# A change to a kernel

A Trainium2 kernel in raw Bass. Each change is traced through the code before it is run; then its result is given, and at the end why.

## The inputs

From the reference program:

~~~python
D_MODEL = 1024
BATCH = 1
SEQ = 1024
DEPTH = 1
HEAD_DIM = 64
ATTN_GROUPS = ((128, 1), (512, 4), (2048, 16))
HEADS_PER_GROUP = 4
N_ATTN_HEADS = HEADS_PER_GROUP * len(ATTN_GROUPS)
ATTN_WIDTH = N_ATTN_HEADS * HEAD_DIM
ATTN_OUT_WIDTH = HEADS_PER_GROUP * HEAD_DIM
LRU_WIDTH = D_MODEL
LRU_BLOCKS = 16
LRU_BLOCK_WIDTH = LRU_WIDTH // LRU_BLOCKS
LRU_C = 8.0
CONV_WIDTH = 4
N_EXPERTS = 16
CAPACITY_FACTOR = 2
EXPERT_FF = 2 * D_MODEL
ROPE_THETA = 10000.0
NORM_EPS = 1e-6
NEG_INF = -1e30
IN_WIDTH = 3 * ATTN_WIDTH + 2 * LRU_WIDTH + 2 * D_MODEL
IN_SPLITS = (ATTN_WIDTH, 2 * ATTN_WIDTH, 3 * ATTN_WIDTH, 3 * ATTN_WIDTH + LRU_WIDTH,
             3 * ATTN_WIDTH + 2 * LRU_WIDTH, 3 * ATTN_WIDTH + 2 * LRU_WIDTH + D_MODEL)
kernel_name = 'hybrid_dilated_attn_rglru_ec_moe_block'
~~~

The reference program's inputs, by name, type and shape:

~~~text
x: float32 [1, 1024, 1024]
c: float32 [1, 1024]
positions: int32 [1, 1024]
w_ada: float32 [1, 1024, 6144]
b_ada: float32 [1, 6144]
norm1_w: float32 [1, 1024]
w_in: float32 [1, 1024, 6400]
q_norm_w: float32 [1, 12, 64]
k_norm_w: float32 [1, 12, 64]
conv_w: float32 [1, 4, 1, 1024]
conv_b: float32 [1, 1024]
lru_w_a: float32 [1, 2, 16, 64, 64]
lru_b_a: float32 [1, 2, 1024]
lru_w_x: float32 [1, 2, 16, 64, 64]
lru_b_x: float32 [1, 2, 1024]
lru_lambda: float32 [1, 2, 1024]
w_attn_branch: float32 [1, 256, 1024]
w_lru_branch: float32 [1, 1024, 1024]
w_out: float32 [1, 1024, 1024]
norm2_w: float32 [1, 1024]
w_router: float32 [1, 1024, 16]
w_gate: float32 [1, 16, 1024, 2048]
w_up: float32 [1, 16, 1024, 2048]
w_down: float32 [1, 16, 2048, 1024]
~~~

## The kernel

This version passes the check below. Parts that the changes do not touch are left out, as marked.

~~~python
from contextlib import ExitStack
import numpy as np
import concourse.bass as bass
from concourse import mybir
P = 128
F32 = mybir.dt.float32
F32R = mybir.dt.float32r
I32 = mybir.dt.int32
U32 = mybir.dt.uint32
ALU = mybir.AluOpType
ACT = mybir.ActivationFunctionType
AX = mybir.AxisListType
D = 1024
T = 1024
KC = D // P
TT = T // P
HALF = 512
HD = 64
GROUPS = 3
ROWS = 32
# ... lines 21 to 28 left out
UNIT = 256
RAW = 3
# ... lines 31 to 39 left out
C_ID = 0
C_ONE = C_ID + P
C_SEL = C_ONE + 1
# ... lines 43 to 47 left out
C_EPS = C_FREQ + 1
C_PI2 = C_EPS + 1
C_END = C_PI2 + 1
A_C, A_N1, A_N2, A_QN, A_KN, A_BADA = 0, 8, 16, 24, 30, 36
# ... lines 52 to 54 left out
def constants():
# ... lines 56 to 60 left out
    half = HD // 2
# ... lines 62 to 77 left out
def fetch_plan():
    plan = [("ada", u, "dve") for u in range(8)]
    ada = lambda u: ("ada", u, "dve")
# ... lines 81 to 89 left out
class Build:
    def __init__(self, nc, ctx, dram):
        self.nc, self.ctx, self.dram = nc, ctx, dram
        self.plan = fetch_plan()
        self.order = {(k, n): u for u, (k, n, _) in enumerate(self.plan)}
# ... lines 95 to 98 left out
        for kind, n, reader in self.plan:
# ... lines 100 to 104 left out
        self.raw_in = [self.sem(f"raw_in{s}") for s in range(RAW)]
# ... lines 106 to 111 left out
        self.issued = 0
# ... lines 113 to 116 left out
    def sb(self, name, shape, dt=F32, ctx=None):
        return (ctx or self.ctx).enter_context(self.nc.sbuf_tensor(name, shape, dt))
    def ps(self, name, shape, ctx):
        return ctx.enter_context(self.nc.psum_tensor(name, shape, F32))
    def sem(self, name):
        return self.ctx.enter_context(self.nc.semaphore(name))
    def source(self, kind, n):
        d = self.dram
        w_in = d["w_in"][0].rearrange("(c p) n -> p c n", p=P)
        rows = lambda w: w.rearrange("(c p) n -> p c n", p=P)
        cols = lambda w, start: w[:, :, start:start + UNIT]
        if kind == "ada":
            return cols(rows(d["w_ada"][0]), n * UNIT)
        if kind == "qk":
            return cols(w_in, (IN_Q if n < 3 else IN_K) + (n % 3) * UNIT)
        if kind == "xy":
            return [w_in[:, :, start + n * P:start + (n + 1) * P] for start in (IN_XR, IN_YR)]
        if kind in ("v", "ga", "gl"):
            start = {"v": IN_V, "ga": IN_GA, "gl": IN_GL}[kind]
            return cols(w_in, start + n * UNIT)
        if kind == "lru":
            return cols(rows(d["w_lru_branch"][0]), n * UNIT)
        if kind == "attn":
            return cols(rows(d["w_attn_branch"][0]), n * UNIT)
        return rows(d["w_out"][0])[:, 2 * n:2 * n + 2, :]
    def unit(self, kind, n):
        s = self.order[(kind, n)] % RAW
        if kind == "out":
            return self.raw[:, s, :].rearrange("p (c n) -> p c n", c=2)
# ... lines 146 to 153 stand in the diff
                group, count = self.freed_by[u - RAW]
                if group == "ada":
                    sp.wait_ge(self.ada_read, count)
                elif k == "out" and self.plan[u - RAW][0] == "out":
                    sp.wait_ge(self.out_read, 1)
                elif group == "split":
                    sp.wait_ge(self.split_ready, 2 * count)
                else:
                    sp.wait_ge(self.raw_pe, count)
            if k == "xy":
                for i, src in enumerate(self.source(k, m)):
                    sp.dma_start(self.item(k, m, i), src).then_inc(self.raw_in[u % RAW], 16)
            else:
                sp.dma_start(self.unit(k, m), self.source(k, m)).then_inc(self.raw_in[u % RAW], 16)
            self.issued += 1
    def arrived(self, eng, kind, n):
        u = self.order[(kind, n)]
        fetches = sum(2 if k == "xy" else 1 for k, _, _ in self.plan[u % RAW:u + 1:RAW])
        eng.wait_ge(self.raw_in[u % RAW], 16 * fetches)
# ... lines 173 to 188 left out
    def split_high(self, act, kind, n, i):
        k = self.items[(kind, n)] + i
        self.arrived(act, kind, n)
        if k >= 2:
            act.wait_ge(self.pair_done, k - 1)
        self.nc.scalar.activation(self.shaped(self.hi, kind, k % 2), self.item(kind, n, i),
                                  ACT.Copy).then_inc(self.hi_ready, 1)
    def split_low(self, dve, kind, n, i):
        k = self.items[(kind, n)] + i
        dve.wait_ge(self.hi_ready, k + 1)
        self.nc.vector.tensor_tensor(self.shaped(self.lo, kind, k % 2), self.item(kind, n, i),
                                     self.shaped(self.hi, kind, k % 2).bitcast(F32),
                                     ALU.subtract).then_inc(self.split_ready, 1)
    def project(self, out2, kind, n, i, moving_hi, moving_lo):
        k = self.items[(kind, n)] + i
        self.nc.tensor.wait_ge(self.split_ready, k + 1)
        whi, wlo = (self.shaped(r, kind, k % 2) for r in (self.hi, self.lo))
        for half in range(2):
            cols = slice(half * HALF, (half + 1) * HALF)
            for c in range(KC):
                for w, a in ((whi, moving_hi), (whi, moving_lo), (wlo, moving_hi)):
                    last = self.nc.tensor.matmul(out2[:, cols], w[:, c, :], a[:, c, cols],
                                                 start=(c == 0 and w is whi and a is moving_hi),
                                                 stop=(c == KC - 1 and w is wlo))
        last.then_inc(self.pair_done, 1)
        return last
class Chain:
    def __init__(self, eng, sem):
        self.eng, self.sem, self.n = eng, sem, 0
# ... lines 218 to 221 left out
def ada_unit(b, dve, chain, u, acc, acc_free, cact):
    b.arrived(dve, "ada", u)
    if u >= 2:
        dve.wait_ge(acc_free, u - 1)
    w = b.unit("ada", u)
    a = acc[:, u % 2, :]
    chain(b.nc.vector.tensor_scalar(a, w[:, 0, :], cact[:, 0:1], None, ALU.mult))
    for c in range(1, KC):
        ins = b.nc.vector.scalar_tensor_tensor(out=a, in0=w[:, c, :], scalar=cact[:, c:c + 1], in1=a,
                                               op0=ALU.mult, op1=ALU.add)
        if c < KC - 1:
            chain(ins)
    ins.then_inc(b.ada_read, 1)
def ada_sum(b, pe, u, acc, acc_free, ps_mod, ones_col):
    pe.wait_ge(b.ada_read, u + 1)
    for i in range(2):
        last = b.nc.tensor.matmul(ps_mod[:, 2 * u + i:2 * u + i + 1], acc[:, u % 2, i * P:(i + 1) * P],
                                  ones_col, start=True, stop=True)
    last.then_inc(acc_free, 1)
def stage_norm(b, g):
# ... lines 242 to 251 stand in the diff
        x = b.sb("x_tok", [P, TT, D], ctx=ctx)
        scratch = b.sb("square_scratch", [P, D], ctx=ctx)
# ... lines 254 to 260 stand in the diff
        const, par_a, par_b, mod, cact, acc = g.const, g.par_a, g.par_b, g.mod, g.cact, g.acc
        x_dram = d["x"][0].rearrange("(t p) n -> p t n", p=P)
# ... lines 263 to 272 stand in the diff
            rows = lambda ap: ap.rearrange("(r p) -> r p", p=P)
            parts = [(rows_a, A_C, d["c"][0]), (rows_a, A_N1, d["norm1_w"][0]), (rows_a, A_N2, d["norm2_w"][0]),
                     (rows_a, A_QN, d["q_norm_w"][0].rearrange("h n -> (h n)")),
                     (rows_a, A_KN, d["k_norm_w"][0].rearrange("h n -> (h n)")),
                     (rows_a, A_BADA, d["b_ada"][0]),
                     (rows_b, B_CW, d["conv_w"][0].rearrange("w o n -> (w o n)")), (rows_b, B_CB, d["conv_b"][0]),
                     (rows_b, B_BA, d["lru_b_a"][0].rearrange("w n -> (w n)")),
                     (rows_b, B_BX, d["lru_b_x"][0].rearrange("w n -> (w n)")),
# ... lines 281 to 289 stand in the diff
                if t:
# ... lines 291 to 343 stand in the diff
            for u in range(8):
                ada_sum(b, pe, u, acc, g.acc_free, ps_mod, const[:, C_ONE:C_ONE + 1])
# ... lines 346 to 352 stand in the diff
                    last = nc.tensor.transpose(ps_x[:, j % 4, i * P:(i + 1) * P], x[:, t, c * P:(c + 1) * P],
                                               const[:, C_ID:C_ID + P])
                last.then_inc(xt_ps, 1)
def stage_qkv(b, g):
    nc, d = b.nc, b.dram
    n_qk = 2 * QK_CHUNKS
    n_heads = 2 * n_qk
    n_v = GROUPS * TT
    with ExitStack() as ctx:
# ... lines 362 to 364 left out
        std_ready, inverted, rstd_hi, rstd_lo = b.sem("qk_std"), b.sem("qk_rstd"), b.sem("rstd_hi"), b.sem("rstd_lo")
        spread_ps, normalised = b.sem("spread_ps"), b.sem("qk_normalised")
        v_ps, v_read, link, mod_ready = b.sem("v_ps"), b.sem("v_read"), b.sem("qkv_link"), b.sem("mod_ready")
        rot = b.sb("rotated", [P, T], ctx=ctx)
        rstd = rot[0:ROWS, :]
# ... lines 370 to 376 left out
        ps_a = b.ps("ps_proj", [P, 4, HALF], ctx)
        ps_s = b.ps("ps_headsums", [P, 2, HALF], ctx)
        ps_r = b.ps("ps_rot", [P, HALF], ctx)
        ps_mod = b.ps("ps_mod1", [P, HALF], ctx)
        const, par_a, mod, cact, acc = g.const, g.par_a, g.mod, g.cact, g.acc
        proj_out = lambda j: ps_a[:, 2 * (j % 2):2 * (j % 2) + 2, :].rearrange("p a n -> p (a n)")
        spread = [ps_r[:, :], ps_s[:, 0, :], ps_s[:, 1, :]]
        lag = 6
        item = lambda j: b.items[("qk", j // 2)] + j % 2
        place = lambda j: (g.q if j < QK_CHUNKS else g.k)[:, j % QK_CHUNKS, :]
        halves = [slice(0, HALF), slice(HALF, T)]
        block = ctx.enter_context(nc.Block())
        @block.sync
        def _(sp):
            sp.dma_start(pos[:, :], d["positions"].to_broadcast([P, T])).then_inc(pos_in, 16)
            b.fetch_until(sp, "v", 2)
# ... lines 393 to 400 stand in the diff
                                         [ROWS, n_heads, HD]), ACT.Copy).then_inc(rstd_hi, 1)
            act.wait_ge(folded, 1)
            nc.scalar.activation(sin[:, :], angle[:, :], ACT.Sin).then_inc(trig, 1)
            nc.scalar.activation(cos[:, :], angle[:, :], ACT.Abs).then_inc(trig, 1)
            act.wait_ge(trig, 2)
            nc.scalar.activation(cos[:, :], cos[:, :], ACT.Sin, scale=-1.0,
                                 bias=const[:, C_PI2:C_PI2 + 1]).then_inc(trig, 1)
            for j in range(n_qk):
                act.wait_ge(b.pair_done, item(j) + 1)
# ... lines 410 to 415 left out
                nc.scalar.activation(raw_qk[:, j % 2, :], proj_out(j), ACT.Identity,
                                     scale=par_a[:, w:w + 1]).then_inc(sq_ready, 1)
                if j + 2 < n_qk:
                    b.split_high(act, "qk", (j + 2) // 2, j % 2)
                else:
                    b.split_high(act, "v", 0, j % 2)
            act.wait_ge(rotated, n_qk)
            act.wait_ge(sum_done, n_qk)
            nc.scalar.activation(rstd[:, :], ps_s[0:ROWS, :, :].rearrange("p a n -> p (a n)"), ACT.Sqrt,
                                 bias=const[0:ROWS, C_EPS:C_EPS + 1]).then_inc(std_ready, 1)
            act.wait_ge(rotated, n_qk)
            for at in range(n_v):
                act.wait_ge(v_ps, at + 1)
                nc.scalar.activation(g.v[:, at // TT, at % TT, :], ps_a[:, at % 4, 0:UNIT], ACT.Copy).then_inc(v_read, 1)
                if at == lag - 4:
                    act.wait_ge(inverted, 1)
                    nc.scalar.activation(r_split[0:ROWS, :], rstd[:, :], ACT.Copy).then_inc(rstd_hi, 1)
                if at % TT == TT - 1 and at < n_v - 1:
                    for i in range(2):
                        b.split_high(act, "v", at // TT + 1, i)
# ... lines 436 to 443 stand in the diff
            c3 = two_pi - c1 - c2
            magic = 1.5 * 2 ** 23
            dve.wait_ge(pos_in, 16)
            chain(nc.vector.tensor_copy(angle[:, :], pos[:, :]))
            chain(nc.vector.tensor_scalar(angle[:, :], angle[:, :], const[:, C_FREQ:C_FREQ + 1], None, ALU.mult))
            chain(nc.vector.tensor_scalar(turns[:, :], angle[:, :], 1 / two_pi, magic, ALU.mult, ALU.add))
            chain(nc.vector.tensor_scalar(turns[:, :], turns[:, :], magic, None, ALU.subtract))
            for part in (c1, c2, c3):
                chain(nc.vector.scalar_tensor_tensor(out=angle[:, :], in0=turns[:, :], scalar=-part,
                                                     in1=angle[:, :], op0=ALU.mult, op1=ALU.add))
# ... lines 454 to 457 left out
            def rotate(j):
# ... lines 459 to 461 left out
                for h in range(2):
                    dve.wait_ge(rot_ps, 2 * j + h + 1)
                    nc.vector.tensor_tensor(rot[:, halves[h]], ps_r[:, :], sin[:, halves[h]], ALU.mult).then_inc(rot_read, 1)
                chain(nc.vector.tensor_tensor(raw, raw, cos[:, :], ALU.mult))
                dve.wait_ge(rot_read, 2 * j + 2)
                nc.vector.tensor_tensor(place(j), rot[:, :], raw, ALU.add).then_inc(rotated, 1)
# ... lines 468 to 476 left out
            dve.wait_ge(std_ready, 1)
            nc.vector.reciprocal(rstd[:, :], rstd[:, :]).then_inc(inverted, 1)
            dve.wait_ge(rstd_hi, 3)
            nc.vector.tensor_tensor(r_split[ROWS:2 * ROWS, :], rstd[:, :], r_split[0:ROWS, :].bitcast(F32), ALU.subtract).then_inc(rstd_lo, 1)
            dve.wait_ge(rotated, n_qk)
            for at in range(n_v + lag):
                m = at - lag
                if m >= 0:
                    j, h = divmod(m, 2)
                    dve.wait_ge(spread_ps, m + 1)
                    qk = place(j)[:, halves[h]]
                    nc.vector.tensor_tensor(qk, qk, spread[m % 3], ALU.mult).then_inc(normalised, 1)
# ... lines 489 to 495 left out
            dve.wait_ge(g.acc_free, 24)
            chain(nc.vector.tensor_tensor(mod[:, 16:48], ps_mod[:, 16:48], par_a[:, A_BADA + 16:A_BADA + 48],
                                          ALU.add))
            nc.vector.scalar_tensor_tensor(out=mod[:, 32:40], in0=mod[:, 32:40], scalar=1.0,
                                           in1=par_a[:, A_N2:A_N2 + 8], op0=ALU.add,
                                           op1=ALU.mult).then_inc(mod_ready, 1)
        @block.tensor
        def _(pe):
            def rotation(j):
# ... lines 505 to 510 left out
                at = C_SEL + ROWS - 2 - 2 * j
# ... lines 512 to 534 left out
            for at in range(n_v):
# ... lines 536 to 538 left out
                if at >= 4:
                    pe.wait_ge(v_read, at - 3)
# ... lines 541 to 551 left out
                if t == TT - 1:
                    pe.wait_ge(v_ps, at + 1)
# ... lines 554 to 562 left out
def stage_attention(b, g):
# ... lines 564 to 566 left out
    with ExitStack() as ctx:
# ... lines 568 to 577 left out
        const = g.const
# ... lines 579 to 588 left out
        def _(pe):
            def scores(u):
# ... lines 591 to 593 left out
                for group in range(GROUPS):
                    q = classes(heads(g.q, group, s))[:, c, i * P:(i + 1) * P]
                    k = heads(g.k, group, s)
                    if group == 0:
                        at = 384 * i
# ... lines 599 to 604 left out
            def transpose(u):
                pe.wait_ge(p_ready, u + 1)
                if u:
                    pe.wait_ge(t_read_act, u)
                    pe.wait_ge(t_read_dve, u)
                if u >= 5 and u % 4 == 1:
                    attn_out(u // 4 - 1)
                for n in range(KEYS // P):
                    last = nc.tensor.transpose(flat_t[:, n * P:(n + 1) * P], prob[:, u % 2, n * P:(n + 1) * P], ident)
                last.then_inc(t_ps, 1)
# ... lines 615 to 642 left out
        def _(act):
            def evacuate(u):
# ... lines 645 to 647 left out
                nc.scalar.activation(prob_t[:, 0:HALF], ps_t[:, 0, :], ACT.Copy).then_inc(t_read_act, 1)
# ... lines 649 to 658 left out
        def _(dve):
            chain = Chain(dve, link)
            def maximum(u):
# ... lines 662 to 679 left out
                nc.vector.tensor_scalar(st[:, 3:4], st[:, 2:3], -1.0, None, ALU.mult).then_inc(max_ready, 1)
# ... lines 681 to 684 left out
            def evacuate(u):
# ... lines 686 to 690 left out
                nc.vector.tensor_copy(prob_t[:, HALF:KEYS], flat_t[:, HALF:KEYS]).then_inc(t_read_dve, 1)
            def normalise(u):
# ... lines 693 to 696 left out
                nc.vector.tensor_scalar(attn[:, tile % 2, s * HD:(s + 1) * HD], ps_o[:, u % 2, 0:HD],
                                        st[:, 5:6], None, ALU.mult).then_inc(o_read, 1)
# ... lines 699 to 709 left out
def stage_lru(b, g):
    nc, d = b.nc, b.dram
    with ExitStack() as ctx:
        names = ["gate_in", "wg_hi", "wg_lo", "zeroed", "conv_done", "xc_hi", "xc_lo", "gates_f", "gates_b",
                 "tanh_f", "tanh_b", "a2_f", "a2_b", "z_f", "z_b", "ix_f", "ix_b", "sqrt_f", "sqrt_b", "u_f", "u_b",
                 "scan_f", "lru_done", "gelu_done", "lam_exp", "decay"]
        sem = {n: b.sem("lru_" + n) for n in names}
        link_dve, link_act = b.sem("lru_link_dve"), b.sem("lru_link_act")
        wg = g.acc[:, :, :].rearrange("p a (w n) -> p (a w) n", n=P)
        wg_hi, wg_lo = b.sb("wg_hi", [P, 4, P], F32R, ctx), b.sb("wg_lo", [P, 4, P], F32R, ctx)
        xc = b.sb("xc", [P, 2, T], ctx=ctx)
        xc_hi, xc_lo = b.sb("xc_hi", [P, T], F32R, ctx), b.sb("xc_lo", [P, T], F32R, ctx)
        recur, inp = b.sb("tanh_r", [P, 2, T], ctx=ctx), b.sb("tanh_i", [P, 2, T], ctx=ctx)
# ... lines 723 to 729 stand in the diff
        col = lambda at: par[:, at:at + 1]
        item = lambda j, i: b.items[("xy", j)] + i
        F, B = 0, 1
        block = ctx.enter_context(nc.Block())
        @block.sync
        def _(sp):
            b.fetch_until(sp, "xy", KC - 1)
        @block.gpsimd
        def _(pool):
# ... lines 739 to 749 left out
        def _(act):
            link = Chain(act, link_act)
            def gate_weights(j):
# ... lines 753 to 755 left out
                nc.scalar.activation(wg_hi[:, :, :], wg[:, :, :], ACT.Copy).then_inc(sem["wg_hi"], 1)
            def conv_high(j):
                act.wait_ge(sem["conv_done"], j + 1)
                if j:
                    act.wait_ge(sem["gates_b"], j)
                nc.scalar.activation(xc_hi[:, :], xc[:, j % 2, :], ACT.Copy).then_inc(sem["xc_hi"], 1)
            def gelu(j):
                act.wait_ge(b.pair_done, item(j, 1) + 1)
                nc.scalar.activation(g.lru_t[:, j, :], flat(ps_y), ACT.Gelu_apprx_tanh).then_inc(sem["gelu_done"], 1)
            def direction(j, way, gates, tanh, z_done, u_done, last_read, a2_done):
# ... lines 766 to 769 left out
                nc.scalar.activation(recur[:, way, :], flat(ps_ga), ACT.Tanh, scale=0.5,
                                     bias=half_bias[:, k:k + 1]).then_inc(sem[tanh], 1)
                if j:
                    act.wait_ge(sem[last_read], j)
                nc.scalar.activation(inp[:, way, :], flat(ps_gx), ACT.Tanh, scale=0.5,
                                     bias=half_bias[:, 16 + k:17 + k]).then_inc(sem[tanh], 1)
                act.wait_ge(sem[tanh], 2 * j + 1)
                link(nc.scalar.activation(decay[:, way, :], recur[:, way, :], ACT.Exp, scale=c4[:, k:k + 1],
                                          bias=c4[:, k:k + 1]))
                link(nc.scalar.activation(root[:, way, :], recur[:, way, :], ACT.Tanh, scale=c4n[:, k:k + 1],
                                          bias=c4n[:, k:k + 1]))
                nc.scalar.activation(recur[:, way, :], decay[:, way, :], ACT.Square).then_inc(sem[a2_done], 1)
            link(nc.scalar.activation(small[:, 0, :], par[:, B_LAM:B_LAM + 16], ACT.Abs))
            nc.scalar.activation(small[:, 0, :], small[:, 0, :], ACT.Exp, scale=-1.0).then_inc(sem["lam_exp"], 1)
# ... lines 784 to 808 left out
        def _(dve):
            link = Chain(dve, link_dve)
            def conv(j):
# ... lines 812 to 823 left out
                ins.then_inc(sem["conv_done"], 1)
# ... lines 825 to 831 left out
            def before_root(j, way, a2, z, tanh, ix):
                dve.wait_ge(sem[a2], j + 1)
                nc.vector.scalar_tensor_tensor(out=root[:, way, :], in0=recur[:, way, :], scalar=1.0,
                                               in1=root[:, way, :], op0=ALU.add, op1=ALU.mult).then_inc(sem[z], 1)
                dve.wait_ge(sem[tanh], 2 * j + 2)
                nc.vector.scalar_tensor_tensor(out=inp[:, way, :], in0=inp[:, way, :], scalar=1.0,
                                               in1=xc[:, j % 2, :], op0=ALU.add, op1=ALU.mult).then_inc(sem[ix], 1)
            def after_root(j, way, root_done, ix, u):
                dve.wait_ge(sem[root_done], j + 1)
                dve.wait_ge(sem[ix], j + 1)
                nc.vector.scalar_tensor_tensor(out=inp[:, way, :], in0=inp[:, way, :], scalar=0.5,
                                               in1=root[:, way, :], op0=ALU.mult, op1=ALU.mult).then_inc(sem[u], 1)
# ... lines 844 to 859 left out
            nc.vector.tensor_scalar(half_bias[:, :], par[:, B_BA:B_BA + 32], 0.5, None,
                                    ALU.mult).then_inc(sem["decay"], 1)
# ... lines 862 to 870 left out
            for j in range(KC):
# ... lines 872 to 882 left out
                nc.vector.tensor_tensor_scan(h, decay[:, F, :], inp[:, F, :], 0.0, ALU.mult,
                                             ALU.add).then_inc(sem["scan_f"], 1)
                after_root(j, B, "sqrt_b", "ix_b", "u_b")
                back = inp[:, B, ::-1]
                link(nc.vector.tensor_tensor_scan(back, decay[:, B, ::-1], back, 0.0, ALU.mult, ALU.add))
                dve.wait_ge(sem["scan_f"], j + 1)
                link(nc.vector.tensor_tensor(h, h, inp[:, B, :], ALU.add))
                dve.wait_ge(sem["gelu_done"], j + 1)
                nc.vector.tensor_tensor(g.lru_t[:, j, :], g.lru_t[:, j, :], h, ALU.mult).then_inc(sem["lru_done"], 1)
        @block.tensor
        def _(pe):
            def gates(j, way, done):
                for a, out in ((0, ps_ga), (1, ps_gx)):
                    w = 2 * way + a
                    for h in range(2):
                        cols = slice(h * HALF, (h + 1) * HALF)
                        for m, (l, r) in enumerate(((wg_hi, xc_hi), (wg_hi, xc_lo), (wg_lo, xc_hi))):
                            last = nc.tensor.matmul(out[:, h, :], l[:, w, :], r[:, cols], start=(m == 0), stop=(m == 2))
                last.then_inc(sem[done], 1)
# ... lines 902 to 918 stand in the diff
    nc = b.nc
    with ExitStack() as ctx:
# ... lines 921 to 927 stand in the diff
        pairs = KC // 2
        kinds = [("ga", 0), ("ga", 1), ("gl", 0), ("gl", 1)]
        item = lambda n, q: b.items[(kinds[q][0], n)] + kinds[q][1]
        block = ctx.enter_context(nc.Block())
        @block.sync
        def _(sp):
            b.fetch_until(sp, "attn", pairs - 1)
        @block.scalar
        def _(act):
            for n in range(pairs):
                for q in range(4):
# ... lines 939 to 941 left out
                    nc.scalar.activation(gate[:, q, :], gate_out(q), ACT.Tanh, scale=0.5).then_inc(gate_tanh, 1)
                    if q < 2:
                        b.split_high(act, "gl", n, q)
# ... lines 945 to 947 left out
        def _(dve):
            for n in range(pairs):
                for q in range(4):
                    if q < 2:
                        b.split_low(dve, "gl", n, q)
                    elif n + 1 < pairs:
                        b.split_low(dve, "ga", n + 1, q - 2)
                dve.wait_ge(gate_tanh, 4 * n + 4)
                for i in range(2):
                    for q, ps, done, read in ((2 + i, ps_l, lru_ps, lru_read), (i, ps_a, branch_ps, attn_read)):
                        dve.wait_ge(done, 2 * n + i + 1)
                        nc.vector.scalar_tensor_tensor(out=gate[:, q, :], in0=gate[:, q, :], scalar=1.0,
                                                       in1=flat(ps), op0=ALU.add, op1=ALU.mult).then_inc(read, 1)
                    dve.wait_ge(lru_read, 2 * n + i + 1)
                    dve.wait_ge(attn_read, 2 * n + i + 1)
                    nc.vector.tensor_tensor(g.merged[:, 2 * n + i, :], gate[:, i, :], gate[:, 2 + i, :],
                                            ALU.add).then_inc(merged_done, 1)
        @block.tensor
# ... lines 966 to 973 stand in the diff
                for i in range(2):
                    cols = slice(i * P, (i + 1) * P)
                    if 2 * n + i:
                        pe.wait_ge(lru_read, 2 * n + i)
                    for h in range(2):
                        for c in range(KC):
                            last = nc.tensor.matmul(ps_l[:, h, :], w_lru[:, c, cols],
                                                    g.lru_t[:, c, h * HALF:(h + 1) * HALF],
                                                    start=(c == 0), stop=(c == KC - 1))
# ... lines 983 to 987 left out
                    for h in range(2):
                        for c in range(2):
                            last = nc.tensor.matmul(ps_a[:, h, :], w_attn[:, c, cols],
# ... lines 991 to 995 left out
def stage_out(b, g, out, h2_dram):
    nc, d = b.nc, b.dram
    with ExitStack() as ctx:
# ... lines 999 to 1001 left out
        sem = {n: b.sem("out_" + n) for n in names}
# ... lines 1003 to 1005 left out
        rows = lambda r: spare[:, r, :] if r < 2 else g.attn_t[:, 0, :]
# ... lines 1007 to 1014 left out
        const, mod = g.const, g.mod
# ... lines 1016 to 1029 left out
        def _(sp):
            sp.dma_start(router[:, :, :], d["w_router"][0].rearrange("(c p) n -> p c n", p=P)
                         ).then_inc(sem["router_in"], 16)
            for t in range(2):
                sp.dma_start(x[:, t, :], x_dram[t * P:(t + 1) * P, :]).then_inc(sem[f"x_in{t}"], 16)
            b.fetch_until(sp, "out", 3)
            for t in range(TT):
                sp.wait_ge(sem["x1_ready"], t + 1)
                sp.dma_start(out[0, t * P:(t + 1) * P, :], x1[:, t % 2, :]).then_inc(sem[f"stored_x1_{t % 2}"], 16)
                if t + 2 < TT:
                    sp.dma_start(x[:, t % 2, :], x_dram[(t + 2) * P:(t + 3) * P, :]).then_inc(sem[f"x_in{t % 2}"], 16)
                sp.wait_ge(sem["h2_ready"], t + 1)
                sp.dma_start(h2_dram[t * P:(t + 1) * P, :], h2[:, t % 2, :]).then_inc(sem[f"stored_h2_{t % 2}"], 16)
            for t in range(2):
                sp.wait_ge(sem[f"stored_x1_{t}"], 8 * TT)
                sp.wait_ge(sem[f"stored_h2_{t}"], 8 * TT)
        @block.scalar
        def _(act):
# ... lines 1048 to 1051 left out
            def m_high(t):
                if t >= 2:
                    act.wait_ge(sem["mix_ps"], t - 1)
                nc.scalar.activation(m_hi[:, t % 2, :, :], g.merged[:, :, t * P:(t + 1) * P],
                                     ACT.Copy).then_inc(sem["m_hi"], 1)
            m_high(0)
            for n in range(4):
                b.arrived(act, "out", n)
                nc.scalar.activation(w_hi[:, 2 * n:2 * n + 2, :], b.unit("out", n), ACT.Copy).then_inc(sem["w_hi"], 1)
            m_high(1)
            for t in range(TT):
# ... lines 1063 to 1069 left out
                nc.scalar.activation(stat[:, t % 2, 1:2], stat[:, t % 2, 0:1], ACT.Sqrt, scale=1.0 / D,
                                     bias=const[:, C_EPS:C_EPS + 1]).then_inc(sem["std"], 1)
# ... lines 1072 to 1076 left out
                nc.scalar.activation(h2_t[:, :, :].rearrange("p c n -> p (c n)"), flat_tr,
                                     ACT.Copy).then_inc(sem["tr_read"], 1)
# ... lines 1079 to 1081 left out
            act.wait_ge(sem["logit_ps"], TT)
            nc.scalar.activation(aff, flat_tr[0:2 * E, 0:HALF], ACT.Copy).then_inc(sem["aff_ready"], 1)
        @block.vector
        def _(dve):
# ... lines 1086 to 1097 left out
            for t in range(TT):
# ... lines 1099 to 1104 left out
                nc.vector.tensor_tensor(x1t, x1t, x[:, t % 2, :], ALU.add).then_inc(sem["x1_ready"], 1)
                if t + 2 < TT:
                    m_low(t + 2)
                dve.wait_ge(sem["std"], t + 1)
# ... lines 1109 to 1111 left out
                nc.vector.tensor_tensor(h2t, h2t, rows(2), ALU.add).then_inc(sem["h2_ready"], 1)
                dve.wait_ge(sem["logit_ps"], t + 1)
                nc.vector.tensor_copy(logits[:, t % 4, t // 4, :], ps_log[:, 0:E]).then_inc(sem["logits"], 1)
            dve.wait_ge(sem["logits"], TT)
# ... lines 1116 to 1121 left out
            nc.vector.tensor_tensor(by_tile, by_tile, soft[:, 2, :].unsqueeze(2).to_broadcast([P, TT, E]),
                                    ALU.mult).then_inc(sem["affinity"], 1)
# ... lines 1124 to 1145 left out
        def _(pe):
            for r in range(3):
                if r >= 2:
                    pe.wait_ge(sem["rows_ready"], r - 1)
                for c in range(KC):
                    at = row_cols[r] + c
# ... lines 1152 to 1170 left out
            for t in range(TT):
# ... lines 1172 to 1174 left out
                for h in range(2):
                    for c in range(KC):
                        if t == 0 and h == 0 and c % 2 == 0:
                            pe.wait_ge(b.out_read, c // 2 + 1)
                        cols = slice(h * HALF, (h + 1) * HALF)
# ... lines 1180 to 1187 left out
            pe.wait_ge(sem["tr_read"], TT)
# ... lines 1189 to 1197 left out
TILES = [("gate", 0), ("up", 0), ("gate", 1), ("up", 1), ("gate", 2), ("up", 2), ("down", 0),
# ... lines 1199 to 1203 left out
TURNS = {2: 0, 4: 1, 7: 2, 8: "x", 9: 3}
TURN_ORDER = [0, 1, 2, "x", 3]
def stage_experts(b, g, out, h2_dram):
    nc, d = b.nc, b.dram
    with ExitStack() as ctx:
# ... lines 1209 to 1213 left out
        h_hi, h_lo = b.sb("moe_h_hi", [P, 4, 4, P], F32R, ctx), b.sb("moe_h_lo", [P, 4, 4, P], F32R, ctx)
# ... lines 1215 to 1220 left out
        silu_ready, hidden_ready = b.sem("moe_silu_ready"), b.sem("moe_hidden_ready")
# ... lines 1222 to 1231 left out
        at = {name: t for t, name in enumerate(TILES)}
        def half(ring, slot, i):
# ... lines 1234 to 1241 left out
        def _(sp):
            def fetch(e, t, tiles_split=None):
# ... lines 1244 to 1251 left out
                if tiles_split is not None:
                    sp.wait_ge(lo_ready, 2 * tiles_split)
                sp.dma_start(dst, src).then_inc(tile_in[t % RAW_TILES], 16)
            for t in range(RAW_TILES):
                fetch(0, t)
            def expert(e, last=False):
                for t in range(RAW_TILES, NT if last else NT + RAW_TILES):
                    split = e * NT + t - RAW_TILES + 1
                    if t == TILES.index(("down", 0)):
                        sp.wait_ge(lo_ready, 2 * split)
                        sp.sem_inc(down_begun, 1)
# ... lines 1263 to 1268 left out
        def _(act):
            def high(e, t):
# ... lines 1271 to 1273 left out
                for i in range(2):
                    nc.scalar.activation(half(w_hi, t % 2, i), half(raw, t % RAW_TILES, i), ACT.Copy).then_inc(hi_ready, 1)
            def turn(count, what):
                src, hi, _ = turn_view(what)
                act.wait_ge(turned, count)
                nc.scalar.activation(hi, src, ACT.Copy).then_inc(turn_hi, 1)
            act.wait_ge(gate2_ps, 1)
            nc.scalar.activation(gate2[:, :], flat_down, ACT.Copy).then_inc(gate2_ready, 1)
# ... lines 1282 to 1284 left out
            def expert(e, last=False):
                for t, (kind, q) in enumerate(TILES):
                    if not last or t + 2 < NT:
                        high(e, t + 2)
                    if t in TURNS and not (last and TURNS[t] == "x"):
                        count = turns_before(e, TURNS[t]) + 1
                        turn(count - 1 if last and t > 8 else count, TURNS[t])
                    if kind == "gate":
                        act.wait_ge(tile_done, e * NT + t + 1)
                        nc.scalar.activation(silu[:, :], gate_bank(q), ACT.Silu).then_inc(silu_ready, 1)
# ... lines 1295 to 1298 left out
        def _(dve):
            def low(e, t):
                for i in range(2):
                    dve.wait_ge(hi_ready, e * (2 * NT) + 2 * t + i + 1)
                    nc.vector.tensor_tensor(half(w_lo, t % 2, i), half(raw, t % RAW_TILES, i),
                                            half(w_hi, t % 2, i).bitcast(F32), ALU.subtract).then_inc(lo_ready, 1)
            def turn(count, what):
                src, hi, lo = turn_view(what)
                dve.wait_ge(turn_hi, count)
# ... lines 1308 to 1311 left out
            def expert(e, last=False):
                for t, (kind, q) in enumerate(TILES):
                    if kind == "up":
                        dve.wait_ge(tile_done, e * NT + t + 1)
                        dve.wait_ge(silu_ready, e * 4 + q + 1)
                        nc.vector.tensor_tensor(hidden[:, :], silu[:, :], up_bank(q), ALU.mult).then_inc(hidden_ready, 1)
                    if not last or t + 2 < NT:
                        low(e, t + 2)
                    if t in TURNS and not (last and TURNS[t] == "x"):
                        count = turns_before(e, TURNS[t]) + 1
# ... lines 1322 to 1324 left out
                for i in range(2):
                    cols = slice(i * HALF, (i + 1) * HALF)
# ... lines 1327 to 1334 left out
        def _(pool):
# ... lines 1336 to 1340 left out
            for e in range(E):
# ... lines 1342 to 1346 left out
                nc.gpsimd.indirect_dma_start(out[0], bass.IndirectOffsetOnAxis(g.slot_token[:, e:e + 1], 0),
                                             y[:, :], None, compute_op=ALU.add).then_inc(scattered, 16)
# ... lines 1349 to 1409 left out
def program(nc, dram, out, debug=None):
    with ExitStack() as ctx:
        b = Build(nc, ctx, dram)
        g = Shared()
        g.const = b.sb("const", [P, C_END])
        g.par_a, g.par_b = b.sb("par_a", [P, A_END]), b.sb("par_b", [P, B_END])
        g.mod, g.cact, g.acc = b.sb("mod", [P, 48]), b.sb("silu_c", [P, KC]), b.sb("acc", [P, 2, UNIT])
        g.acc_free = b.sem("acc_free")
        g.slot_gate, g.slot_token = b.sb("slot_gate", [P, E]), b.sb("slot_token", [P, E], U32)
        with ExitStack() as mixer:
            b.rings(mixer)
            g.h_hi = b.sb("h_hi", [P, KC, T], F32R, mixer)
            g.h_lo = b.sb("h_lo", [P, KC, T], F32R, mixer)
            g.attn_t = b.sb("attn_t", [P, 2, T], ctx=mixer)
            stage_norm(b, g)
            with ExitStack() as qkv:
                g.q = b.sb("q", [P, QK_CHUNKS, T], ctx=qkv)
                g.k = b.sb("k", [P, QK_CHUNKS, T], ctx=qkv)
                g.v = b.sb("v", [P, GROUPS, TT, UNIT], ctx=qkv)
# ... lines 1429 to 1437 stand in the diff
            if debug: debug("out", b, g)
        stage_experts(b, g, out, h2_dram)
        if debug: debug("end", b, g)
def kernel(**inputs):
    import concourse.bacc as bacc
    from concourse.bass_utils import run_bass_kernel_spmd
    nc = bacc.Bacc("TRN2", target_bir_lowering=False, num_devices=1)
    arrays, dram = {}, {}
    for name in INPUTS:
        a = constants() if name == "const" else np.ascontiguousarray(inputs[name])
        arrays[f"in_{name}"] = a
        dram[name] = nc.dram_tensor(f"in_{name}", a.shape, mybir.dt.from_np(a.dtype), kind="ExternalInput").ap()
    out = nc.dram_tensor("out_x", (1, T, D), F32, kind="ExternalOutput").ap()
# ... lines 1451 to 1453 left out
~~~

## The check

Each version is built for the chip and then run in the instruction-level simulator with its race detector on. The run must end, and the outputs must be finite and agree with the reference within bounds. A version can fail by a data race, a semaphore race, a deadlock, NaN or inf, wrong values, a read of memory that it has not written, or a refusal by the build. The simulator fills memory that was never written with NaN and refuses most reads of bytes that still belong to an earlier tile.

## Change 1, to the kernel above

~~~diff
--- before.py
+++ after.py
@@ -146,8 +146,9 @@
         c = 2 if kind == "attn" else KC
         return self.raw[:, s, 0:c * UNIT].rearrange("p (c n) -> p c n", c=c)
     def fetch_until(self, sp, kind, n):
-        last = min(self.order[(kind, n)] + RAW, len(self.plan) - 1)
-        while self.issued <= last:
+        self.fetch_count(sp, min(self.order[(kind, n)] + RAW + 1, len(self.plan)))
+    def fetch_count(self, sp, total):
+        while self.issued < total:
             u = self.issued
             k, m, _ = self.plan[u]
             if u >= RAW:
@@ -242,10 +243,12 @@
     nc, d = b.nc, b.dram
     with ExitStack() as ctx:
         x_in = [b.sem(f"x_in{i}") for i in range(2)]
-        rows_in, const_in = b.sem("rows_in"), b.sem("const_in")
+        rows_in, const_in, rest_in = b.sem("rows_in"), b.sem("const_in"), b.sem("const_rest_in")
+        c_in, c_ps, rstd_ready = b.sem("c_in"), b.sem("c_ps"), b.sem("rstd_ready")
         par_ps, par_ready, silu_ready = b.sem("par_ps"), b.sem("par_ready"), b.sem("silu_ready")
         squares, std_ready, xn_ready = b.sem("squares"), b.sem("std_ready"), b.sem("xn_ready")
-        xt_ps, xt_read, h_hi, h_lo = b.sem("xt_ps"), b.sem("xt_read"), b.sem("h_hi"), b.sem("h_lo")
+        xt_ps, h_hi, h_lo = b.sem("xt_ps"), b.sem("h_hi"), b.sem("h_lo")
+        h32_dve, h32_act, mod_ready = b.sem("h32_dve"), b.sem("h32_act"), b.sem("mod1_ready")
         link = b.sem("norm_link")
         rows_a = b.sb("rows_a", [A_END, P], ctx=ctx)
         rows_b = b.sb("rows_b", [B_END, P], ctx=ctx)
@@ -254,7 +257,7 @@
         ss = b.sb("sum_squares", [P, TT], ctx=ctx)
         std = b.sb("std", [P, TT], ctx=ctx)
         rstd = b.sb("rstd", [P, TT], ctx=ctx)
-        h32 = b.sb("h32", [P, 2, HALF], ctx=ctx)
+        h32 = b.sb("h32", [P, 4, HALF], ctx=ctx)
         ps_par = b.ps("ps_par", [P, HALF], ctx)
         ps_mod = b.ps("ps_mod0", [P, HALF], ctx)
         ps_x = b.ps("ps_x", [P, 4, HALF], ctx)
@@ -263,10 +266,12 @@
         block = ctx.enter_context(nc.Block())
         @block.sync
         def _(sp):
-            sp.dma_start(const[:, :], d["const"]).then_inc(const_in, 16)
+            sp.dma_start(const[:, 0:C_SEL], d["const"][:, 0:C_SEL]).then_inc(const_in, 16)
+            b.fetch_count(sp, 2)
             sp.dma_start(x[:, 0:4, :], x_dram[:, 0:4, :]).then_inc(x_in[0], 16)
-            b.fetch_until(sp, "ada", 0)
+            b.fetch_count(sp, 3)
             sp.dma_start(x[:, 4:8, :], x_dram[:, 4:8, :]).then_inc(x_in[1], 16)
+            sp.dma_start(const[:, C_SEL:], d["const"][:, C_SEL:]).then_inc(rest_in, 16)
             b.fetch_until(sp, "ada", 7)
         @block.scalar
         def _(act):
@@ -281,9 +286,9 @@
                      (rows_b, B_LAM, d["lru_lambda"][0].rearrange("w n -> (w n)"))]
             for tile, at, ap in parts:
                 n = ap.shape[0] // P
-                act.dma_start(tile[at:at + n, :], rows(ap)).then_inc(rows_in, 16)
-            act.wait_ge(par_ready, 2)
-            nc.scalar.activation(cact[:, :], par_a[:, A_C:A_C + KC], ACT.Silu).then_inc(silu_ready, 1)
+                act.dma_start(tile[at:at + n, :], rows(ap)).then_inc(c_in if at == A_C and tile is rows_a else rows_in, 16)
+            act.wait_ge(c_ps, 1)
+            nc.scalar.activation(cact[:, :], ps_par[:, 2 * P:2 * P + KC], ACT.Silu).then_inc(silu_ready, 1)
             for t in range(TT):
                 if t % 4 == 0:
                     act.wait_ge(x_in[t // 4], 16)
@@ -291,53 +296,76 @@
                     act.wait_ge(squares, t)
                 nc.scalar.activation(scratch[:, :], x[:, t, :], ACT.Square,
                                      accum_out=ss[:, t:t + 1]).then_inc(squares, 1)
+            act.wait_ge(rest_in, 16)
             act.wait_ge(squares, TT)
             nc.scalar.activation(std[:, :], ss[:, :], ACT.Sqrt, scale=1.0 / D,
                                  bias=const[:, C_EPS:C_EPS + 1]).then_inc(std_ready, 1)
-            for j in range(2 * KC):
-                c, half = j // 2, j % 2
-                act.wait_ge(xt_read, j + 1)
-                nc.scalar.activation(g.h_hi[:, c, half * HALF:(half + 1) * HALF], h32[:, j % 2, :],
-                                     ACT.Copy).then_inc(h_hi, 1)
+            act.wait_ge(rstd_ready, 1)
+            for t in range(TT):
+                nc.scalar.activation(x[:, t, :], x[:, t, :], ACT.Identity, scale=rstd[:, t:t + 1]).then_inc(xn_ready, 1)
+            for i in range(2):
+                b.split_high(act, "qk", 0, i)
+            act.wait_ge(mod_ready, 1)
+            for j in range(0, 2 * KC, 2):
+                c = j // 2
+                act.wait_ge(xt_ps, j + 2)
+                if j >= 4:
+                    act.wait_ge(h_lo, j - 2)
+                nc.scalar.activation(h32[:, (j + 1) % 4, :], ps_x[:, (j + 1) % 4, :], ACT.Identity,
+                                     scale=mod[:, 8 + c:9 + c], bias=mod[:, c:c + 1]).then_inc(h32_act, 1)
+                act.wait_ge(h32_dve, c + 1)
+                nc.scalar.activation(g.h_hi[:, c, 0:HALF], h32[:, j % 4, :], ACT.Copy).then_inc(h_hi, 1)
+                act.wait_ge(h32_act, c + 1)
+                nc.scalar.activation(g.h_hi[:, c, HALF:T], h32[:, (j + 1) % 4, :], ACT.Copy).then_inc(h_hi, 1)
         def low(dve, j):
             c, cols = j // 2, slice(j % 2 * HALF, (j % 2 + 1) * HALF)
             dve.wait_ge(h_hi, j + 1)
-            nc.vector.tensor_tensor(g.h_lo[:, c, cols], h32[:, j % 2, :], g.h_hi[:, c, cols].bitcast(F32),
+            nc.vector.tensor_tensor(g.h_lo[:, c, cols], h32[:, j % 4, :], g.h_hi[:, c, cols].bitcast(F32),
                                     ALU.subtract).then_inc(h_lo, 1)
         @block.vector
         def _(dve):
             chain = Chain(dve, link)
+            dve.wait_ge(silu_ready, 1)
+            for u in range(3):
+                ada_unit(b, dve, chain, u, acc, g.acc_free, cact)
             dve.wait_ge(par_ps, 1)
             nc.vector.tensor_copy(par_a[:, :], ps_par[:, 0:A_END]).then_inc(par_ready, 1)
             nc.vector.tensor_copy(par_b[:, :], ps_par[:, P:P + B_END]).then_inc(par_ready, 1)
-            dve.wait_ge(silu_ready, 1)
-            for u in range(4):
+            for u in range(3, 8):
                 ada_unit(b, dve, chain, u, acc, g.acc_free, cact)
-            dve.wait_ge(std_ready, 1)
-            chain(nc.vector.reciprocal(rstd[:, :], std[:, :]))
-            for t in range(TT):
-                nc.vector.tensor_scalar(x[:, t, :], x[:, t, :], rstd[:, t:t + 1], None,
-                                        ALU.mult).then_inc(xn_ready, 1)
-            for u in range(4, 8):
-                ada_unit(b, dve, chain, u, acc, g.acc_free, cact)
+                if u == 5:
+                    dve.wait_ge(std_ready, 1)
+                    nc.vector.reciprocal(rstd[:, :], std[:, :]).then_inc(rstd_ready, 1)
+            for i in range(2):
+                b.split_low(dve, "qk", 0, i)
+            dve.wait_ge(par_ready, 2)
             dve.wait_ge(g.acc_free, 8)
             chain(nc.vector.tensor_tensor(mod[:, 0:16], ps_mod[:, 0:16], par_a[:, A_BADA:A_BADA + 16], ALU.add))
-            chain(nc.vector.scalar_tensor_tensor(out=mod[:, 8:16], in0=mod[:, 8:16], scalar=1.0,
-                                                 in1=par_a[:, A_N1:A_N1 + 8], op0=ALU.add, op1=ALU.mult))
-            for j in range(2 * KC):
-                c, half = j // 2, j % 2
+            nc.vector.scalar_tensor_tensor(out=mod[:, 8:16], in0=mod[:, 8:16], scalar=1.0, in1=par_a[:, A_N1:A_N1 + 8],
+                                           op0=ALU.add, op1=ALU.mult).then_inc(mod_ready, 1)
+            dve.wait_ge(mod_ready, 1)
+            def modulate(c):
+                j = 2 * c
                 dve.wait_ge(xt_ps, j + 1)
-                if j >= 2:
-                    dve.wait_ge(h_lo, j - 1)
-                nc.vector.tensor_scalar(h32[:, j % 2, :], ps_x[:, j % 4, :], mod[:, 8 + c:9 + c],
-                                        mod[:, c:c + 1], ALU.mult, ALU.add).then_inc(xt_read, 1)
-                if j:
-                    low(dve, j - 1)
-            low(dve, 2 * KC - 1)
+                if j >= 4:
+                    dve.wait_ge(h_lo, j - 3)
+                nc.vector.tensor_scalar(h32[:, j % 4, :], ps_x[:, j % 4, :], mod[:, 8 + c:9 + c],
+                                        mod[:, c:c + 1], ALU.mult, ALU.add).then_inc(h32_dve, 1)
+            modulate(0)
+            for c in range(KC):
+                if c + 1 < KC:
+                    modulate(c + 1)
+                dve.wait_ge(h32_dve, c + 1)
+                low(dve, 2 * c)
+                low(dve, 2 * c + 1)
         @block.tensor
         def _(pe):
             pe.wait_ge(const_in, 16)
-            pe.wait_ge(rows_in, 16 * 11)
+            pe.wait_ge(c_in, 16)
+            nc.tensor.transpose(ps_par[:, 2 * P:2 * P + KC], rows_a[A_C:A_C + KC, :],
+                                const[0:KC, C_ID:C_ID + KC]).then_inc(c_ps, 1)
+            pe.wait_ge(rows_in, 16 * 10)
+            pe.wait_ge(silu_ready, 1)
             nc.tensor.transpose(ps_par[:, 0:A_END], rows_a[:, :], const[0:A_END, C_ID:C_ID + A_END])
             nc.tensor.transpose(ps_par[:, P:P + B_END], rows_b[:, :],
                                 const[0:B_END, C_ID:C_ID + B_END]).then_inc(par_ps, 1)
@@ -346,7 +374,7 @@
             for j in range(2 * KC):
                 c, half = j // 2, j % 2
                 if j >= 4:
-                    pe.wait_ge(xt_read, j - 3)
+                    pe.wait_ge(h32_act if half else h32_dve, c - 1)
                 for i in range(4):
                     t = 4 * half + i
                     pe.wait_ge(xn_ready, TT)
@@ -393,8 +421,6 @@
             b.fetch_until(sp, "ada", 23)
         @block.scalar
         def _(act):
-            for i in range(2):
-                b.split_high(act, "qk", 0, i)
             for at in (0, ROWS):
                 nc.scalar.activation(head_rows[at:at + ROWS, :, :],
                                      const[at:at + ROWS, C_ID + at:C_ID + at + n_heads].unsqueeze(2).to_broadcast(
@@ -436,8 +462,6 @@
         @block.vector
         def _(dve):
             chain = Chain(dve, link)
-            for i in range(2):
-                b.split_low(dve, "qk", 0, i)
             two_pi = 2 * np.pi
             c1 = 6.28125
             c2 = float(np.round((two_pi - c1) * 2 ** 21) / 2 ** 21)
@@ -723,7 +747,7 @@
         decay, root = b.sb("decay", [P, 2, T], ctx=ctx), b.sb("root", [P, 2, T], ctx=ctx)
         small = b.sb("small", [P, 4, 16], ctx=ctx)
         c4, c4n, half_bias = b.sb("c4", [P, 16], ctx=ctx), b.sb("c4n", [P, 16], ctx=ctx), b.sb("hb", [P, 32], ctx=ctx)
-        ps_x, ps_y = b.ps("ps_xr", [P, 2, HALF], ctx), b.ps("ps_yr", [P, 2, HALF], ctx)
+        ps_x, ps_y = g.ps_proj[:, 0:2, :], g.ps_proj[:, 2:4, :]
         ps_ga, ps_gx = b.ps("ps_gate_a", [P, 2, HALF], ctx), b.ps("ps_gate_x", [P, 2, HALF], ctx)
         flat = lambda t: t[:, :, :].rearrange("p a n -> p (a n)")
         par = g.par_b
@@ -902,17 +926,16 @@
             b.project(flat(ps_x), "xy", 0, 0, g.h_hi, g.h_lo)
             b.project(flat(ps_y), "xy", 0, 1, g.h_hi, g.h_lo)
             for j in range(KC):
-                if j + 1 < KC:
-                    pe.wait_ge(sem["conv_done"], j + 1)
-                    b.project(flat(ps_x), "xy", j + 1, 0, g.h_hi, g.h_lo)
+                kind, m = ("xy", j + 1) if j + 1 < KC else ("ga", 0)
+                pe.wait_ge(sem["conv_done"], j + 1)
+                b.project(flat(ps_x), kind, m, 0, g.h_hi, g.h_lo)
                 pe.wait_ge(sem["wg_lo"], j + 1)
                 pe.wait_ge(sem["xc_lo"], j + 1)
                 if j:
                     pe.wait_ge(sem["tanh_b"], 2 * j)
                 gates(j, F, "gates_f")
-                if j + 1 < KC:
-                    pe.wait_ge(sem["gelu_done"], j + 1)
-                    b.project(flat(ps_y), "xy", j + 1, 1, g.h_hi, g.h_lo)
+                pe.wait_ge(sem["gelu_done"], j + 1)
+                b.project(flat(ps_y), kind, m, 1, g.h_hi, g.h_lo)
                 pe.wait_ge(sem["tanh_f"], 2 * j + 2)
                 gates(j, B, "gates_b")
 def stage_merge(b, g):
@@ -921,7 +944,7 @@
         gate_tanh, branch_ps, merged_done = b.sem("gate_tanh"), b.sem("branch_ps"), b.sem("merged_done")
         lru_ps, lru_read, attn_read = b.sem("lru_branch_ps"), b.sem("lru_branch_read"), b.sem("attn_branch_read")
         gate = b.sb("gate", [P, 4, T], ctx=ctx)
-        ps_g = b.ps("ps_gates", [P, 4, HALF], ctx)
+        ps_g = g.ps_proj
         ps_l, ps_a = b.ps("ps_lru", [P, 2, HALF], ctx), b.ps("ps_attn", [P, 2, HALF], ctx)
         flat = lambda t: t[:, :, :].rearrange("p a n -> p (a n)")
         gate_out = lambda n: ps_g[:, 2 * (n % 2):2 * (n % 2) + 2, :].rearrange("p a n -> p (a n)")
@@ -966,8 +989,9 @@
         def _(pe):
             for n in range(pairs):
                 for q, (kind, i) in enumerate(kinds):
-                    if 4 * n + q >= 2:
-                        pe.wait_ge(gate_tanh, 4 * n + q - 1)
+                    if 4 * n + q < 2:
+                        continue
+                    pe.wait_ge(gate_tanh, 4 * n + q - 1)
                     b.project(gate_out(q), kind, n, i, g.h_hi, g.h_lo)
                 w_lru, w_attn = b.unit("lru", n), b.unit("attn", n)
                 b.arrived(pe, "lru", n)
@@ -1429,9 +1453,11 @@
                 stage_qkv(b, g)
                 stage_attention(b, g)
             g.lru_t = b.sb("lru_t", [P, KC, T], ctx=mixer)
-            stage_lru(b, g)
-            g.merged = b.sb("merged", [P, KC, T], ctx=mixer)
-            stage_merge(b, g)
+            with ExitStack() as banks:
+                g.ps_proj = b.ps("ps_projected", [P, 4, HALF], banks)
+                stage_lru(b, g)
+                g.merged = b.sb("merged", [P, KC, T], ctx=mixer)
+                stage_merge(b, g)
             if debug: debug("merge", b, g)
             h2_dram = nc.dram_tensor("h2_rows", (T, D), F32).ap()
             stage_out(b, g, out, h2_dram)
~~~

### Trace

1. The hunks in order.
 - `fetch_until` is split into `fetch_count(total)`.
 - `stage_norm` semaphores: `rest_in`, `c_in`, `c_ps`, `rstd_ready`, `h32_dve`, `h32_act`, `mod_ready` come in and `xt_read` goes.
 - `h32` grows from 2 to 4 slots.
 - The sync queue loads `const` in two parts and reorders the fetches.
 - Scalar queue: `c` gets its own semaphore, SiLU reads `ps_par`, Scalar normalises `x`, splits qk 0, and takes the odd halves of the modulation.
 - Vector queue: new order, `modulate(c)`.
 - Tensor queue: early transpose of `c`, and new waits on the four `ps_x` banks.
 - `stage_qkv` loses the split of qk 0.
 - `stage_lru`: `ps_x`, `ps_y` become views of `g.ps_proj`, and the last trip projects ga 0.
 - `stage_merge` reuses `g.ps_proj` and skips its first two projections.
 - `program` opens the `banks` scope.

2. Fetch counts. The old loop ran while `issued <= min(order+3, len-1)`; the new one runs while `issued < min(order+4, len)`, which is the same set. `fetch_count(sp, 2)` and `(sp, 3)` issue units 0, 1, 2, all below `RAW`, so none waits and the `x` and `const` loads behind them are not held. `("ada", 7)` gives a total of 11, so units 8, 9, 10 wait for ada 5, 6, 7 to be read.

3. Is each part of `const` loaded before it is read? `C_SEL = C_ONE + 1`, so the first DMA covers the identity and the ones column, which are what Tensor reads after `const_in`. `C_EPS` is in the second part; Scalar waits `rest_in` at 16 before the Sqrt. Vector passes `std_ready` and Tensor passes `xn_ready`, both later than that wait, so the selectors and `C_FREQ` are ordered for the next stage. The two DMAs write disjoint columns.

4. Early `c`. `parts` has six entries for `rows_a` and five for `rows_b`. The entry with `at == A_C` in `rows_a` goes to `c_in`, leaving ten, which matches `16 * 10`; a zero offset in `rows_b` is excluded by `tile is rows_a`. The transpose takes 8 partitions and writes columns 256 to 263 of the one-bank `ps_par`. Could Tensor's later parameter transposes write that bank while Scalar reads it? The Trainium skill's PSUM page says that two engines on one bank and quadrant raise a collision even at different columns. `pe.wait_ge(silu_ready, 1)` stands before them, and Vector reads only after `par_ps`. No overlap remains.

5. Does the new order in the norm stage cycle? Vector at u=2 needs `acc_free` 1. Tensor reaches `ada_sum(0)` after `rows_in` and `silu_ready`, without waiting for Vector's copies, so it supplies it. At u=5 Vector waits `std_ready`, which Scalar gives from `x_in`, `rest_in` and its own squares. Scalar then gets `rstd_ready`, normalises eight tiles, and splits qk 0, whose unit waits for ada 5, already read before Vector's stop. Vector finishes 6 and 7 with Tensor's sums, then `split_low` waits `hi_ready` 1 and 2, which Scalar gives before it waits on `mod_ready`. The queue order closes.

6. Dependencies there. `rstd` is written by Vector and read after `rstd_ready`. `x` is overwritten in place only after `squares` reached 8. The second `mod` instruction follows a `chain` on the first, and both Vector and Scalar wait `mod_ready`. `cact` is read after `silu_ready`. The split rings come from `b.rings(mixer)`, which precedes `stage_norm`; items 0 and 1 have no earlier user, and qkv no longer repeats them.

7. Modulation ring. For c=0, Vector writes slot 0 from bank 0 and Scalar slot 1 from bank 1; c=1 takes 2 and 3. At c=2, Vector (j=4) waits `h_lo` 1, the end of low 0, which read slot 0; Scalar waits `h_lo` 2, the end of low 1, which read slot 1. Last trip, j=14: Vector waits 11, low 10, slot 2; Scalar waits 12, low 11, slot 3. Each low follows the high copy through `h_hi`, so the Copy's read is finished too. Same-engine reads are waited: `h32_dve` c+1 before low, `h32_act` c+1 before the second Copy.

8. Bank reuse on Tensor: j=4 waits `h32_dve` 1, the read of bank 0 for c=0; j=5 waits `h32_act` 1; j=15 waits `h32_act` 6, the read of j=11 in bank 3. Even banks are read only by Vector and odd ones only by Scalar. Progress: Vector enters loop c with `modulate(c+1)`, needing `xt_ps` 2c+3; Tensor needs `h32_dve` c for that, given earlier. Its own `h_lo` bound 2c-1 is below the 2c lows already issued. Scalar's bound 2c-2 comes from Vector's loop c-2, whose modulate needs only `xt_ps` 2c-1. No cycle.

9. PSUM sizes: norm 1+1+4 banks; lru 4+2+2 = 8; merge 4+2+2 = 8, exactly full. `banks` holds only PSUM, so `merged` keeps its SBUF order. `h32` gains 4 KiB in a stage without q, k and v, which take 72 KiB in the next. Six net semaphores are added; the left-out lists prevent an exact total. "mod1_ready" differs from qkv's "mod_ready".

10. ga 0 in lru. Who splits it before Tensor waits? Merge's loops split gl n, then ga n+1, never ga 0, and its Scalar and Vector blocks begin directly with the loop, so in the working code an earlier stage splits it. `("xy", 7)` with a lead of three units covers the fetch. The split needs `pair_done` k-1, met by xy 7's projections in trip 6. The risk is its place: if Scalar split ga 0 after its trip-7 gates, Tensor would now wait before those gates and hang. That line is left out. For j below 7 the split of item 0 of xy j+1 must precede Scalar's gate work of trip j, since Tensor projects it before `gates(j, F)`, and the split of item 1 must precede the backward gate work, since Tensor projects it before `gates(j, B)`; one shared branch would place ga 0 likewise.

11. Bank safety on that trip: `conv_done` 8 guards `ps_x` and `gelu_done` 8 guards `ps_y`. For earlier j, `gelu(j)` must precede the backward gate work, so j=7 fits if the loop is uniform. Items 0 and 1 land in banks 0-1 and 2-3, exactly `gate_out(0)` and `gate_out(1)`. Merge's first real projection, q=2, waits `gate_tanh` 1. `pair_done` keeps item order, because xy 7, ga 0 and gl 0 remain consecutive. Slicing a view again is also done on `b.unit`.

12. Weighing: no printed line gives a fault. The riskiest new access is the ga 0 projection into `ps_x`, closed by `pe.wait_ge(sem["conv_done"], j + 1)` and the `split_ready` wait in `project`; the residual doubt is the unseen split position, which would show as a hang. The forecast is a pass.

Verdict before the run: it passes the check (chance of passing: 84 in 100).

### Result

The version passed the check.

## Why change 1 passed

A near version failed with a data race:

~~~text
PsumBankConflict: PSUM bank conflict (core 0): PE WRITE(ps_par) and the earlier Activation READ(ps_par) both use PSUM bank 0, partitions 0-31, and nothing orders them: the earlier instruction is Activation instruction #12 and engine PE is only synchronized with Activation instructions through #0.
Prior Instruction I-75 : ACT Activation wait:S[c_ps]>=1 out=[dt.float32@silu_c_set:[[8, 128], [1, 8]]] in=[dt.float32@ps_par_set+256:[[512, 128], [1, 8]], 0, 1, 0] func=ActivationFunctionType.Silu  update:S[silu_ready]++1
[cut]
~~~

From that version to this one:

~~~diff
--- before.py
+++ after.py
@@ -148,6 +148,6 @@
     def fetch_until(self, sp, kind, n):
         self.fetch_count(sp, min(self.order[(kind, n)] + RAW + 1, len(self.plan)))
-    def fetch_count(self, sp, count):
-        while self.issued < count:
+    def fetch_count(self, sp, total):
+        while self.issued < total:
             u = self.issued
             k, m, _ = self.plan[u]
@@ -366,4 +366,5 @@
                                 const[0:KC, C_ID:C_ID + KC]).then_inc(c_ps, 1)
             pe.wait_ge(rows_in, 16 * 10)
+            pe.wait_ge(silu_ready, 1)
             nc.tensor.transpose(ps_par[:, 0:A_END], rows_a[:, :], const[0:A_END, C_ID:C_ID + A_END])
             nc.tensor.transpose(ps_par[:, P:P + B_END], rows_b[:, :],
~~~

The easiest place to break was the bank of `ps_par`. The change lets Scalar read it directly: `nc.scalar.activation(cact[:, :], ps_par[:, 2 * P:2 * P + KC], ACT.Silu)`, while Tensor still has two parameter transposes to write into the same one-bank tile, at columns 0 and 128 onward.

The columns are disjoint, but the rule goes by bank and partitions. The message states it for the checker ("both use PSUM bank 0, partitions 0-31, and nothing orders them"), and the Trainium skill's PSUM page states it for the chip: Tensor writing while Scalar reads one bank and quadrant is a collision, even at disjoint columns.

What keeps it right is `pe.wait_ge(silu_ready, 1)` between `pe.wait_ge(rows_in, 16 * 10)` and those transposes. `silu_ready` is incremented by the SiLU itself, so the read has completed.

The near version lacks exactly that line; its other difference is a parameter renamed from `count` to `total`. `rows_in` is raised by DMAs and orders nothing against the SiLU, hence "PE is only synchronized with Activation instructions through #0". The earlier instruction in the message is that SiLU, reading `ps_par_set+256`; the PE write is likely the `rows_a` transpose, the first after the gap.

The trace in hindsight. The forecast was right, and step 4 decided it: it asked whether the parameter transposes could meet Scalar's read in that bank, named the bank rule, and closed it with the very line the near version lacks. The near run confirms both.

Step 12 ranked the `ga 0` projection as the riskiest access instead; the printed near failure lies in step 4's place.

Steps 10 and 11 rested on left-out lines: where ga 0 is split in `stage_lru`, and where `gelu(j)` stands in the loop. The pass settles both doubts in the simulator: no hang, and no bank conflict on `ps_x` or `ps_y`. Step 9 left the semaphore total unformed; the build accepted it.

To carry over. When a change makes a second engine read a PSUM tile directly, check that every other engine's later write to that bank and quadrant, even at disjoint columns, is ordered after that read, as here by a wait on a semaphore raised by it; a wait on DMA arrivals such as `rows_in` does not order it.
